# A change to a kernel

A Trainium2 kernel in raw Bass. Each change is traced through the code before it is run; then its result is given, and at the end why.

## The inputs

From the reference program:

~~~python
D_MODEL = 1024
BATCH = 1
SEQ = 512
DEPTH = 1
MEM_LEN = 256
HEAD_DIM = 64
ATTN_WIDTH = D_MODEL // 2
N_Q_HEADS = ATTN_WIDTH // HEAD_DIM
N_KV_HEADS = N_Q_HEADS // 4
Q_PER_KV = N_Q_HEADS // N_KV_HEADS
WINDOW = 128
BLOCK = 128
CONV_CH = D_MODEL // 4
CONV_WIDTH = 31
MEM_WIDTH = D_MODEL // 4
N_MEM_HEADS = MEM_WIDTH // HEAD_DIM
MIX_WIDTH = ATTN_WIDTH + CONV_CH + MEM_WIDTH
ROPE_THETA = 500000.0
ROPE_DIM = HEAD_DIM // 4
D_FF = 256 * math.ceil(8 * D_MODEL / 3 / 256)
EPS = 1e-6
Q_COLS = N_Q_HEADS * HEAD_DIM
KV_COLS = N_KV_HEADS * HEAD_DIM
GLU_COLS = 2 * CONV_CH
MQ_COLS = N_MEM_HEADS * HEAD_DIM
IN_COLS = Q_COLS + 2 * KV_COLS + GLU_COLS + MQ_COLS
SPLITS = [Q_COLS, Q_COLS + KV_COLS, Q_COLS + 2 * KV_COLS, Q_COLS + 2 * KV_COLS + GLU_COLS]
DEPTH_2 = 2
N_MIXERS = 2
N_HEADS = 16
N_KV_HEADS_2 = 4
GROUP = N_HEADS // N_KV_HEADS_2
IDX_HEADS = 8
IDX_DIM = 64
TOPK_MAX = 256
Q_BLOCK = 128
ROPE_THETA_2 = 10000.0
CONV_WIDTH_2 = 3
NORM_EPS = 1e-6
def setup_inputs(seed=0):
    out = dict(first_inputs(seed))
    for name, value in second_inputs(seed + 1).items():
        if name != "x":
            out[name + "_2"] = value
    return out
def setup_inputs(seed=0):
    import zlib
    import numpy as np
    out = dict(_drawn_inputs(seed))
    spreads = {}
    factors = {'g_q': 7.972,
     'g_k': 7.877,
     'sinks': 64.0,
     'b_dw': 3.859,
     'g_conv_ln': 2.918,
     'b_conv_ln': 8.0,
     'g_mem': 8.0,
     'g_mq': 8.0,
     'g_mk': 8.0,
     'norm1_g_2': 4.602,
     'norm2_g_2': 7.299,
     'attn_q_norm_g_2': 8.0,
     'attn_k_norm_g_2': 8.0,
     'idx_k_ln_g_2': 8.0,
     'idx_k_ln_b_2': 8.0}
    for name, (base, spread) in spreads.items():
        noise = np.random.default_rng([zlib.crc32(name.encode()), seed]).standard_normal(out[name].shape)
        drawn = base * np.exp(spread * noise) if base else spread * noise
        out[name] = __import__('jax').numpy.asarray(drawn.astype(out[name].dtype))
    for name, factor in factors.items():
        out[name] = (out[name] * factor).astype(out[name].dtype)
    return out
~~~

## The kernel

This version passes the check below. Parts that the changes do not touch are left out, as marked.

~~~python
import numpy as np
import concourse.bass as bass
from concourse import mybir
F32 = mybir.dt.float32
F32R = mybir.dt.float32r
BF16 = mybir.dt.bfloat16
I32 = mybir.dt.int32
ALU = mybir.AluOpType
ACT = mybir.ActivationFunctionType
AX = mybir.AxisListType
T = 512
NF = 22
NEG = -1.0e30
FLOOR = -3.0e38
KB = 1024
# ... lines 16 to 38 left out
    def matmul(self, out, lhsT, rhs, start, stop):
        n = _free(rhs)
        self.columns = n * lhsT.shape[0] / 128
        return (0.417 if lhsT.dtype == F32R else 1.67) * n + 2
    def transpose(self, out, in_, ident):
        self.columns = 128
        return 54.0
    def activation(self, out, in_, func, bias=0.0, scale=1.0, accum_out=None):
        t = 93 + 0.834 * _free(in_)
        for k in (bias, scale):
            if type(k) is not float:
                t += 93
        return t + (93 if accum_out is not None else 0)
    def tensor_tensor(self, out, in0, in1, op):
        if self.kind == "gp":
            if op == ALU.pow:
                return 630 + 160.0 * _free(in0)
            return 150 + 2.11 * _free(in0)
        return 69 + 1.042 * _free(in0)
    def scalar_tensor_tensor(self, out, in0, scalar, in1, op0, op1):
        return 69 + 1.042 * _free(in0) + (0 if type(scalar) is float else 61)
# ... lines 60 to 85 left out
        self.before = line.last.get(thread)
# ... lines 87 to 98 left out
        self.was, self.board.thread = self.board.thread, self.name
# ... lines 100 to 110 left out
class Line:
# ... lines 112 to 118 left out
    def wait(self, *marks):
        _flat(marks, self.held.setdefault(self.thread(), []))
# ... lines 121 to 128 left out
    def do(self, make, *marks):
        return self.add(make, marks, self.sem, 1)
    def go(self, make, *marks):
        self.add(make, marks, None, 0)
    def dma(self, slot, out, in_, *marks):
        return self.add(lambda e: e.dma_start(out, in_), marks, slot.sem, 16)
    def emit(self, engine):
        seen = {}
        for op in self.order:
# ... lines 138 to 143 left out
            if op.sem is not None:
# ... lines 145 to 155 left out
def arrange(board, slack=100.0):
# ... lines 157 to 185 left out
    while left:
# ... lines 187 to 219 left out
        if op.sem is not None:
# ... lines 221 to 241 left out
def two_blocks(nc, d, out_t, stage=99, dbg=None):
# ... lines 243 to 245 left out
    dv = Line(board, nc.alloc_semaphore("dv"), "dv")
    ac = Line(board, nc.alloc_semaphore("ac"), "ac")
    gp = Line(board, nc.alloc_semaphore("gp"), "gp")
    sp = Line(board, nc.alloc_semaphore("sp"), "sp")
    on = lambda name: Thread(board, name)
    base = (nc.sbuf_base + 63) // 64 * 64
    top = [base]
    def keep(name, shape, dtype):
        n = 4
        for s in shape[1:]:
            n *= s
        at = top[0]
        top[0] += (n + 63) // 64 * 64
        return nc.alloc_sbuf_tensor_at("s_" + name, shape, dtype, offset=at)
    X = keep("x", [128, 8, T], F32)
    n_at = top[0]
    NH = keep("nh", [128, 8, T], F32R)
    NL = keep("nl", [128, 8, T], F32R)
    arena = top[0]
    HH = keep("hh", [128, NF, T], F32R)
    HL = keep("hl", [128, NF, T], F32R)
    NRAW, NSPLIT = 4, 3
    RAW = [keep(f"raw{i}", [128, 1024], F32) for i in range(NRAW)]
    WH = [keep(f"wh{i}", [128, 1024], F32R) for i in range(NSPLIT)]
    WL = [keep(f"wl{i}", [128, 1024], F32R) for i in range(NSPLIT)]
# ... lines 271 to 277 stand in the diff
    MOD = keep("mod", [128, 96], F32)
    ones = keep("ones", [128, 1], F32)
    half = keep("mhalf", [128, 64], F32)
# ... lines 281 to 285 left out
    SS = keep("ss", [128, 80], F32)
    RR = keep("rr", [128, 80], F32)
    small = keep("small", [128, 3, 40], F32)
    newt = keep("newt", [128, 32], F32)
# ... lines 290 to 295 left out
    assert top[0] <= 229344, top[0]
    print('left', 229344 - top[0])
    def vec(name, a=0, n=1):
        s = VEC[name][0] + a
        return V[:, s:s + n]
    ident = C[:, 0:128]
    def at(name, shape, dtype, offset):
        return nc.alloc_sbuf_tensor_at("s_" + name, shape, dtype, offset=offset)
    PS = nc.alloc_psum_tensor("ps", [128, 8, 512], F32)
    free = [[] for _ in range(8)]
    def slot(name):
        return Slot(nc.alloc_semaphore(name))
    m_v = sp.dma(slot("io_v"), V[:, :], d["vec"])
# ... lines 309 to 371 left out
    def prep(number):
        with on("w"):
            split_to(number)
    def split_to(number):
        while len(w_ready) <= number and st["prep"] < len(stream):
# ... lines 377 to 386 left out
            else:
# ... lines 388 to 390 left out
                m1 = ac.do(lambda e, raw=raw, s=s, n=n: e.activation(WH[s][:, 0:n], raw[:, 0:n], ACT.Copy),
                           raw_mark[i], was)
                m2 = lo_on["e"].do(lambda e, raw=raw, s=s, n=n: e.tensor_tensor(
                    WL[s][:, 0:n], raw[:, 0:n], f32r(WH[s][:, 0:n]), ALU.subtract), raw_mark[i], m1, was)
# ... lines 395 to 403 left out
    def mm3(out, a, b, start, stop, mark=False):
        ah, al = a
        bh, bl = b
# ... lines 407 to 412 stand in the diff
    m_ones = dv.do(lambda e: e.memset(ones[:, :], 1.0))
    m_half = dv.do(lambda e: e.memset(half[:, :], -0.5))
# ... lines 415 to 426 left out
    class Norm:
# ... lines 428 to 431 left out
        def add(self, m, mark, src=None):
            src = X[:, m, :] if src is None else src
            if m == 0:
                self.acc = ac.do(lambda e: e.activation(ACC[:, :], src, ACT.Square), mark, *acc_free)
                return
            i, t, was = tt.take()
            sq = ac.do(lambda e: e.activation(t[:, :], src, ACT.Square), mark, was)
# ... lines 439 to 444 left out
        def early(self):
            pe.wait(self.acc, m_ones, free[6])
            for b in range(4):
                pe.go(lambda e, b=b: e.matmul(PS[:, 6, b:b + 1], ACC[:, b * 128:(b + 1) * 128], ones[:, :],
                                              start=b == 0, stop=False))
            self.begun = True
        def finish(self, eps=1e-6, scale=1.0 / 1024):
# ... lines 452 to 463 left out
    acc_free = []
    rc_free = []
    rb_free = []
    rb_reads = []
    def spread(mark):
        pe.wait(mark, m_c, free[7])
# ... lines 470 to 476 left out
        free[7] = [m2]
# ... lines 478 to 485 left out
    n_free = []
    h_free = [[]]
    def project(w, bank, xin, rhs_pair, nk=8, beside=None):
        i, wh, wl, marks = w
        pe.wait(marks, free[bank])
        for k in range(nk):
            pe.wait(xin[k])
# ... lines 493 to 500 left out
    def project2(banks, xin):
        units = [take(NSPLIT - 1), take(NSPLIT - 2)]
        for (i, wh, wl, marks), bank in zip(units, banks):
            pe.wait(marks, free[bank])
        for k in range(8):
            pe.wait(xin[k])
# ... lines 507 to 513 left out
    def ffn(xin, post, rmark_fn, tail, norm, beside={}):
        rmark = None
        hm = []
        was = h_free[0]
# ... lines 518 to 557 left out
        for m in range(8):
            bank = 4 + m % 2
            for a, b in ((0, 8), (8, 15), (15, 22)):
                i, wh, wl, marks = take()
                pe.wait(marks, free[bank])
                for k in range(a, b):
                    pe.wait(hm[k])
# ... lines 565 to 628 left out
    def rope(x, C, S, nf, mark, tables, q=None):
# ... lines 630 to 632 left out
        for k in x.shape[1:]:
            n *= k
        if len(x.shape) == 4:
            form = dict(h=x.shape[2], f=x.shape[3])
            v1 = t1[:, 0:n].rearrange("p (b h f) -> p b h f", **form)
            v2 = t2[:, 0:n].rearrange("p (b h f) -> p b h f", **form)
            f = lambda t: t.unsqueeze(2).to_broadcast([128, x.shape[1], x.shape[2], t.shape[2]])
        else:
            v1 = t1[:, 0:n].rearrange("p (h f) -> p h f", f=x.shape[2])
            v2 = t2[:, 0:n].rearrange("p (h f) -> p h f", f=x.shape[2])
            f = lambda t: t.unsqueeze(1).to_broadcast([128, x.shape[1], t.shape[1]])
        lo, hi = slice(0, nf), slice(nf, 2 * nf)
        a = (q or dv).do(lambda e: e.tensor_tensor(v1, x, f(C), ALU.mult), mark, tables, w1)
        b = dv.do(lambda e: e.tensor_tensor(v2[..., lo], x[..., hi], f(S[..., lo]), ALU.mult), mark, tables, w2)
        c = dv.do(lambda e: e.tensor_tensor(v2[..., hi], x[..., lo], f(S[..., hi]), ALU.mult), mark, tables, w2)
# ... lines 648 to 651 left out
    def rsqrt(y, x, t, *marks, between=lambda: None):
        yi, xi = y.bitcast(I32), x.bitcast(I32)
        a = dv.do(lambda e: e.tensor_scalar(yi, xi, 1, None, ALU.logical_shift_right), *marks)
        a = dv.do(lambda e: e.tensor_scalar(yi, yi, -1.0, float(0x5F3759DF), ALU.mult, ALU.add), a)
        for _ in range(3):
            between()
            a = dv.do(lambda e: e.tensor_tensor(t, y, y, ALU.mult), a)
            between()
            a = dv.do(lambda e: e.scalar_tensor_tensor(t, t, -0.5, x, ALU.mult, ALU.mult), a)
            between()
            a = dv.do(lambda e: e.scalar_tensor_tensor(y, t, 1.5, y, ALU.add, ALU.mult), a)
        return a
    def head_sums(x, ss, n, mark):
        squares, sums = [], []
        for a in range(0, n, 8):
# ... lines 667 to 670 left out
            s = dv.do(lambda e, a=a, k=k, t=t: e.tensor_reduce(
                ss[:, a:a + k], t[:, 0:k * 64].rearrange("p (h f) -> p h f", f=64), AX.X, ALU.add), sq)
            tt.give(i, s)
            squares.append(sq)
            sums.append(s)
        return squares, sums
    def head_inverse(ss, r, n, sums, between=lambda: None):
        m = dv.do(lambda e: e.tensor_scalar(ss[:, 0:n], ss[:, 0:n], 1.0 / 64, 1e-6, ALU.mult, ALU.add), sums)
        return rsqrt(r[:, 0:n], ss[:, 0:n], newt[:, 0:n], m, between=between)
    def head_rms(x, ss, r, n, mark, between=lambda: None):
        return head_inverse(ss, r, n, head_sums(x, ss, n, mark)[1], between)
# ... lines 682 to 689 stand in the diff
            b = dv.do(lambda e: e.tensor_tensor(lo, src, f32r(hi), ALU.subtract), a, was)
        else:
            a = ac.do(lambda e: e.activation(hi, src, ACT.Copy, scale=scale), mark, was)
            b = dv.do(lambda e: e.scalar_tensor_tensor(lo, src, scale, f32r(hi), ALU.mult, ALU.subtract), a, was)
        if bank is not None:
            free[bank] = [b]
        return [a, b]
# ... lines 697 to 710 left out
    def tables1():
        R = ROPE1
        m = angles(0, 8, C[:, 384:392], R[0], R[1])
        m_rope1.extend([m, with_gain(8, R[0], R[1], vec("gq_r", 0, 16), R[2], R[3], m),
                        with_gain(8, R[0], R[1], vec("gk_r", 0, 16), R[4], R[5], m)])
    def tables2():
        R = ROPE2
        m = angles(1, 32, C[:, 392:424], R[0], R[1])
        m_rope2.extend([m, with_gain(32, R[0], R[1], vec("gq2", 0, 64), R[2], R[3], m),
                        with_gain(32, R[0], R[1], vec("gk2", 0, 64), R[4], R[5], m)])
    ffn(list(xin), True, nn.finish, tail1(n2, "g_mix"), n2, {3: tables1, 6: tables2})
    norm = n2
    def finish():
# ... lines 724 to 726 left out
        sp.wait(ends)
# ... lines 728 to 746 left out
    def softmax_rows(P, heads, nk, read, bias, den, rd, marks, extra=None):
        pm = []
        for h in heads:
            pm.append(ac.do(lambda e, h=h: e.activation(P[:, h, nk], read(h)[0], ACT.Exp, bias=bias[:, h:h + 1],
                                                        accum_out=den[:, h:h + 1], **read(h)[1]), marks))
        return pm
    def normalise(P, heads, nk, rd, mark):
        return [gp.do(lambda e, h=h: e.tensor_scalar(P[:, h, nk], P[:, h, nk], rd[:, h:h + 1], 0.0,
# ... lines 755 to 773 left out
                products.pop(0)()
    kraw = at("kraw", [128, 4, 128], F32, arena + 48 * KB)
    qraw = at("qraw", [128, 4, 512], F32, arena + 40 * KB)
# ... lines 777 to 790 stand in the diff
    MVl = at("mvl", [128, 2, 256], F32R, arena + 38 * KB)
    PTh = [at(f"pth{i}", [128, 512], F32R, arena + (40 + 4 * i) * KB) for i in range(4)]
    PTl = [at(f"ptl{i}", [128, 512], F32R, arena + (42 + 4 * i) * KB) for i in range(4)]
    YH = at("yh", [128, 8, T], F32R, arena + 56 * KB)
    YL = at("yl", [128, 8, T], F32R, arena + 72 * KB)
    memh = at("memh", [128, 8, 256], F32R, arena + 56 * KB)
    meml = at("meml", [128, 8, 256], F32R, arena + 72 * KB)
    CACC = at("cacc", [128, 2, T], F32, arena + 64 * KB)
    CACC2 = at("cacc2", [128, T], F32, arena + 68 * KB)
    CTMP = at("ctmp", [128, T], F32, arena + 84 * KB + 512)
    HPAD = at("hpad", [128, 2, 544], F32, arena + 80 * KB)
    PP = [at(f"pp{i}", [128, 8, 256], F32, n_at + 8 * i * KB) for i in range(3)]
    lo_on["e"] = gp
    was = h_free[0]
    xin1 = list(xin)
    blk = lambda b: slice(b * 128, (b + 1) * 128)
# ... lines 807 to 816 left out
    def conv_steps():
        for j, c in taps:
            w = vec("w_dw", c * 31 + j)
            if j == 0:
                conv_m[c] = dv.do(lambda e, c=c, w=w: e.tensor_scalar(
                    CACC[:, c, :], HPAD[:, c, 0:512], w, vec("b_dw", c), ALU.mult, ALU.add), hp[c], pad, was)
# ... lines 823 to 827 left out
    def conv_steps2():
        held = None
        for j in range(NDVE, 31):
            w = vec("w_dw", 31 + j)
# ... lines 832 to 852 left out
        free[gb] = [a]
# ... lines 854 to 857 left out
        free[ab] = [a]
# ... lines 859 to 867 left out
    def mem_steps():
        for m in range(8):
            g = vec("g_mem", m)
            src = memraw[:, m, :]
# ... lines 872 to 883 left out
    def token_major(groups, banks, xpair, xmarks, nblk, cols, per, beside=None, k=0):
        for u in range(groups):
            i, wh, wl, marks = take()
            pe.wait(marks)
            kk = min(per, 8 - k)
            for q in range(kk):
                pe.wait(xmarks[k])
                w = (wh[:, q * cols:(q + 1) * cols], wl[:, q * cols:(q + 1) * cols])
                for b in range(nblk):
                    if k == 0:
                        pe.wait(free[banks[b]])
# ... lines 895 to 916 left out
    with on("k"):
# ... lines 918 to 923 left out
    def mem_norm():
        pe.wait(macc, m_ones, free[6])
# ... lines 926 to 928 left out
        acc_free[:] = [m]
        a = dv.do(lambda e: e.tensor_scalar(SS[:, 64:66], PS[:, 6, 0:2], 1.0 / 1024, 1e-6, ALU.mult, ALU.add), m)
        free[6] = [a]
        m_rmem[:] = [gp.do(lambda e: e.tensor_tensor(RR[:, 64:66], SS[:, 64:66], half[:, 0:2], ALU.pow), a, m_half)]
    with on("mem"):
        mem_norm()
    with on("rmq"):
# ... lines 936 to 938 left out
    n_free[:] = [mq_]
    with on("q"):
        qm = []
        for b in range(4):
            a = ac.do(lambda e, b=b: e.activation(qraw[:, b, :], PS[:, b, :], ACT.Copy, scale=rc[:, b:b + 1]), mq_, was)
# ... lines 944 to 947 left out
    def memb(k, b):
        s = slice(b * 128, (b + 1) * 128)
        return memh[:, k, s], meml[:, k, s]
    with on("q"):
# ... lines 952 to 954 left out
    with on("rq"):
        m_rq = head_inverse(SS[:, 0:32], rq, 32, sums)
# ... lines 957 to 975 stand in the diff
    def mkv_out():
        for b in range(2):
            r = RR[:, 64 + b:65 + b]
            mkm.append(ac.do(lambda e, b=b, r=r: e.activation(mkraw[:, b, :], PS[:, 6 + b, 0:256], ACT.Copy, scale=r),
                             mm_, m_rmem, n_free))
            mvm.append(two_parts(MVh[:, b, :], MVl[:, b, :], PS[:, 6 + b, 256:512], mm_, was, scale=r, bank=6 + b))
    def mk_norm():
        m_rmk = head_rms(mkraw[:, :, :].rearrange("p b n -> p (b n)"), SS[:, 56:64], rmk, 8, mkm)
        m_mk.append(dv.do(lambda e: e.tensor_tensor(mk8, mk8, rmk.unsqueeze(2).to_broadcast([128, 8, 64]),
                                                    ALU.mult), m_rmk))
# ... lines 986 to 993 stand in the diff
    for i in range(3):
        pp.give(i, n_free)
    t_bank = Ring([4, 5])
    o_bank = Ring([6, 7])
    small_free = [[], [], []]
    sinks = vec("sinks", 0, 8)
# ... lines 1000 to 1005 stand in the diff
    s_bank = Ring([0, 1])
    def new_step():
        st_ = Step()
        st_.s, st_.pi, st_.was_p = pp.take()
        st_.P = PP[st_.pi]
        st_.o = st_.s % 3
        st_.small = lambda j, n: small[:, st_.o, 8 * j:8 * j + n]
        st_.ms = {}
        return st_
    def window(n):
        st_ = new_step()
        P = st_.P
        k0 = 0 if n == 0 else (n - 1) * 128
        c0 = 128 if n == 0 else 0
        nk = slice(c0, 256)
        mx, nm, den, rd, sk = (st_.small(j, 8) for j in range(5))
        st_.pm = [None, None]
        def soft(g):
            def f():
                hs = slice(4 * g, 4 * g + 4)
                tops = []
                for i in range(4):
                    e_ = 4 * g + i
                    m = dv.do(lambda e, i=i, e_=e_: e.tensor_tensor_reduce(
                        P[:, e_, nk], PS[:, 2 * g + i // 2, i % 2 * 256 + c0:i % 2 * 256 + 256], C[:, 128 + c0:384],
                        rq[:, n * 8 + 2 * i + g:n * 8 + 2 * i + g + 1], FLOOR, ALU.add, ALU.max, mx[:, e_:e_ + 1]),
                        st_.ms[2 * (i | 1) + g], m_rq8, m_c, st_.was_p, small_free[st_.o])
# ... lines 1033 to 1037 left out
                pm = softmax_rows(P, range(4 * g, 4 * g + 4), nk, lambda h: (P[:, h, nk], {}), nm, den, rd, b)
# ... lines 1039 to 1041 left out
                st_.pm[g] = normalise(P, range(4 * g, 4 * g + 4), nk, rd, c)
                small_free[st_.o] = [small_free[st_.o] if g else None, st_.pm[g][-1]]
            return f
        def score(i):
            def f():
                pe.wait(kT, qT[i])
                for g in range(2):
# ... lines 1049 to 1059 stand in the diff
                if first:
                    st_.ob = o_bank.take()[1]
                bank_t = t_bank.take()[1]
                m = transposes(bank_t, [(P[:, 4 * g + i, c * 128:(c + 1) * 128], i * 128) for i in range(4)], st_.pm[g])
                if g == 1 and last:
                    pp.give(st_.pi, m)
                    p_last.append(m)
                k, kk, pw = pt.take()
                parts = two_parts(PTh[kk][:, :], PTl[kk][:, :], PS[:, bank_t, :], m, pw, bank=bank_t)
                ob = st_.ob
                def product():
                    pe.wait(parts, vm)
                    if first:
                        pe.wait(free[ob])
                    kb = n - 1 + c
                    m = mm3(PS[:, ob, :], (Vh[:, kb, :], Vl[:, kb, :]), (PTh[kk][:, :], PTl[kk][:, :]),
                            first, last, mark=True)
                    pt.give(k, m)
                    if last:
                        rows = slice(64 * g, 64 * g + 64)
                        src = PS[rows, ob, :].rearrange("p (i t) -> p i t", i=4)
                        ym[n].append(two_parts(YH[rows, 0:4, blk(n)], YL[rows, 0:4, blk(n)], src, m, mem_used,
# ... lines 1082 to 1085 left out
        st_.scores = [score(i) for i in range(4)]
        st_.softs = [soft(0), soft(1)]
        st_.turns = [turn(g, c, c == chunks[0], c == chunks[-1]) for g in range(2) for c in chunks]
        return st_
    def memory_step(n):
        st_ = new_step()
# ... lines 1092 to 1094 left out
        nk = slice(0, 256)
        def rest():
# ... lines 1097 to 1099 left out
            a = dv.do(lambda e: e.tensor_reduce(mx, PS[:, b0:b0 + 2, :].rearrange("p a (h k) -> p (a h) k", k=256),
                                                AX.X, ALU.max), list(st_.ms.values()), small_free[st_.o])
            a = dv.do(lambda e: e.scalar_tensor_tensor(pair(nm), pair(mx), -1.0, rgp, ALU.mult, ALU.mult), a, m_rmq8)
            pm = []
            for h in range(4):
                j = h % 2 * 2 + h // 2
                pm.append(ac.do(lambda e, h=h, j=j: e.activation(
                    P[:, h, :], PS[:, b0 + j // 2, j % 2 * 256:j % 2 * 256 + 256], ACT.Exp, bias=nm[:, j:j + 1],
                    scale=r[:, h:h + 1], accum_out=den[:, h:h + 1]), a, st_.was_p))
                free[b0 + j // 2] = [pm[-1]]
            c = dv.do(lambda e: e.reciprocal(rd, den), pm)
            st_.pm = normalise(P, range(4), nk, rd, c)
            small_free[st_.o] = [st_.pm[-1]]
        def score(p):
# ... lines 1114 to 1128 stand in the diff
                if c == 0:
                    st_.ob = o_bank.take()[1]
                    st_.pts = []
                bank_t = t_bank.take()[1]
                m = transposes(bank_t, [(P[:, h, blk(c)], h * 128) for h in range(4)], st_.pm)
                if c == 1:
                    pp.give(st_.pi, m)
                    p_last.append(m)
                k, kk, pw = pt.take()
                parts = two_parts(PTh[kk][:, :], PTl[kk][:, :], PS[:, bank_t, :], m, pw, bank=bank_t)
# ... lines 1139 to 1142 left out
                def product():
                    pe.wait(mvm, free[ob])
                    for p in range(2):
                        for c in range(2):
                            k, kk, parts = pts[c]
                            pe.wait(parts)
                            m = mm3(PS[:, ob, p * 256:p * 256 + 256], (MVh[:, c, blk(p)], MVl[:, c, blk(p)]),
# ... lines 1150 to 1153 left out
                    for g in range(2):
                        rows = slice(64 * g, 64 * g + 64)
                        src = PS[rows, ob, :].rearrange("p (a t) -> p a t", a=2)[:, :, g * 128:g * 128 + 128]
                        ym[4 + n].append(two_parts(YH[rows, 6:8, blk(n)], YL[rows, 6:8, blk(n)], src, m,
# ... lines 1158 to 1160 left out
        st_.scores = [score(0), score(1)]
        st_.softs = [rest]
        st_.turns = [turn(0), turn(1)]
        return st_
    def conv_norm_mean():
        pe.wait(conv_m, m_onesq, free[2])
# ... lines 1167 to 1175 left out
        free[2] = [a]
        return sq
    def conv_norm_var(sq):
        pe.wait(free[2])
# ... lines 1180 to 1187 left out
        free[2] = [a]
        return gp.do(lambda e: e.tensor_tensor(rc[:, :], rv[:, :], half[:, 0:4], ALU.pow), a, rc_free)
    def conv_out(mark):
        pe.wait(mark, m_c, free[3])
# ... lines 1192 to 1204 left out
        free[3] = [a]
# ... lines 1206 to 1209 left out
    def go_through(st_, name):
        for f in st_.scores:
            with on("s" + name):
                f()
        for i, f in enumerate(st_.softs):
            with on(f"x{name}{i}"):
                f()
        for i, f in enumerate(st_.turns):
            g = i * len(st_.softs) // len(st_.turns)
            with on(f"t{name}{g}"):
                f()
            with on(f"p{name}{g}"):
# ... lines 1222 to 1224 left out
    with on("mq"):
# ... lines 1226 to 1231 left out
    with on("mk"):
# ... lines 1233 to 1237 left out
    conv_all.extend(conv_m)
    with on("cn"):
        sq = conv_norm_mean()
        mark = conv_norm_var(sq)
        conv_out(mark)
    for n in range(4):
        go_through(memory_step(n), f"m{n}")
# ... lines 1245 to 1250 stand in the diff
    ymarks.update({k: [ym[4 + n] for n in range(4)] for k in (6, 7)})
    ymarks.update({k: ym_conv for k in (4, 5)})
    def out_projection(A, B, marks, korder, tail, norm):
        for m_ in range(8):
            bank = 4 + m_ % 2
            i, wh, wl, wm = take()
            pe.wait(wm, free[bank])
            for n, k in enumerate(korder):
                if m_ == 7 and n == 7:
                    norm.early()
                pe.wait(marks[k])
                c = k * 128
                mk = mm3(PS[:, bank, :], (wh[:, c:c + 128], wl[:, c:c + 128]), (A[:, k, :], B[:, k, :]),
# ... lines 1264 to 1267 left out
    def tail_add(norm, gname):
        def tail(m, bank, mark):
# ... lines 1270 to 1273 left out
            xin[m] = times_g(m, gname, a, [n_free, p_last])
# ... lines 1275 to 1288 left out
    for l in range(2):
        for k, g in ((1, "n1g"), (4, "n2g")):
            s_ = MOD[:, l * 48 + k * 8:l * 48 + k * 8 + 8]
            m_mod.append(dv.do(lambda e, s_=s_, g=g, l=l: e.scalar_tensor_tensor(
                s_, s_, 1.0, vec(g, l * 8, 8), ALU.add, ALU.mult), m_b))
# ... lines 1294 to 1296 left out
    def modulated(norm, l, half_):
# ... lines 1298 to 1300 left out
        def low(m, i, t, n, h):
            lo = dv.do(lambda e: e.tensor_tensor(NL[:, m, :], t[:, :], f32r(NH[:, m, :]), ALU.subtract),
                       n, h, n_free)
            xin[m] = [h, lo]
            tt.give(i, h, lo)
        for m in range(8):
# ... lines 1307 to 1310 left out
            h = ac.do(lambda e, m=m, t=t, A=A, B=B: e.activation(NH[:, m, :], t[:, :], ACT.Identity,
                                                                 bias=B, scale=A), a, m_mod, n_free)
            n = gp.do(lambda e, t=t, A=A, B=B: e.tensor_scalar(t[:, :], t[:, :], A, B, ALU.mult, ALU.add), a, h, m_mod)
            x_read[m] = [x_read[m], a]
            if late is not None:
# ... lines 1316 to 1318 left out
        free[7] = [a]
    def tail2(norm, l, part, out=False):
        def tail(m, bank, mark):
# ... lines 1322 to 1325 left out
            if norm is not None:
                norm.add(m, a)
                x_read[m] = [norm.acc if m < 7 else norm.last[2]]
        return tail
# ... lines 1330 to 1339 stand in the diff
    MK = at("mk", [128, 1152], BF16, arena + 48 * KB + 4608)
    q2raw = at("q2raw", [128, 2, 4, 512], F32, arena + 56 * KB)
# ... lines 1342 to 1349 stand in the diff
    wiraw = at("wiraw", [128, 4, 8], F32, arena + 86 * KB)
    kih = at("kih", [128, T], F32R, cact_at)
    kil = at("kil", [128, T], F32R, cact_at + 2 * KB)
    OH, OL = NH, NL
    lo_on["e"] = gp
    was = h_free[0]
# ... lines 1356 to 1358 left out
    with on("kk"):
        for b in range(4):
            kim.append(ac.do(lambda e, b=b: e.activation(kiraw[:, b, 0:64], PS[:, 4 + b, 256:320], ACT.Copy),
                             m_kk, was))
            wim.append(ac.do(lambda e, b=b: e.activation(wiraw[:, b, :], PS[:, 4 + b, 320:328], ACT.Copy,
                                                         scale=float(8 ** -0.5 * 64 ** -0.5)), was))
            k2m.append(ac.do(lambda e, b=b: e.activation(k2raw[:, b, :], PS[:, 4 + b, 0:256], ACT.Copy), was))
            free[4 + b] = [k2m[-1]]
    m_qi = token_major(4, (0, 1, 2, 3), nxb, xin, 4, 512, 2)
    with on("ki"):
# ... lines 1369 to 1377 left out
        c = dv.do(lambda e: e.tensor_tensor(ki, ki, full4(s4), ALU.subtract), a)
# ... lines 1379 to 1384 left out
        a = dv.do(lambda e: e.tensor_tensor(ki, ki, over4(vec("ig", 0, 64)), ALU.mult), a, m_v)
        a = dv.do(lambda e: e.tensor_tensor(ki, ki, over4(vec("ib", 0, 64)), ALU.add), a)
        a = rope(kiraw[:, :, 0:64].unsqueeze(2), R[0][:, :, :], R[1][:, :, :], 32, a, m_rope2)
        m_ki = dv.do(lambda e: e.tensor_copy(kiraw[:, :, 64:128], kiraw[:, :, 0:64]), a)
    with on("k2"):
        m_rk2 = head_rms(k2raw[:, :, :].rearrange("p b n -> p (b n)"), SS[:, 0:16], RR[:, 0:16], 16, k2m)
        k16 = k2raw[:, :, :].rearrange("p b (h f) -> p (b h) f", f=64)
        m_k2 = []
        for a_ in range(0, 16, 8):
# ... lines 1394 to 1397 left out
            v4 = k2raw[:, b_:b_ + 2, :].rearrange("p b (h f) -> p b h f", f=64)
            m_k2.append(rope(v4, R[4][:, b_:b_ + 2, :], R[5][:, b_:b_ + 2, :], 32, a, m_rope2))
    qim = []
    for b in range(4):
        with on(f"qi{b}"):
            a = ac.do(lambda e, b=b: e.activation(qiraw[:, b, :], PS[:, b, :], ACT.Copy), m_qi, was)
            free[b] = [a]
            qim.append(rope(qiraw[:, b, :].rearrange("p (h f) -> p h f", f=64), R[0][:, b, :], R[1][:, b, :], 32,
                            a, m_rope2, gp))
    with on("ki"):
# ... lines 1408 to 1427 stand in the diff
    mk_m = {}
    idx_done = []
    it = Ring([at(f"it{i}", [128, T], F32, arena + (40 + 2 * i) * KB) for i in range(4)])
    def index(b):
        nk = (b + 1) * 128
        o = off[b]
# ... lines 1434 to 1444 stand in the diff
                          ms, tw, was)
                free[bank] = [a]
                w = wiraw[:, b, h:h + 1]
                if h == 0:
                    m1 = dv.do(lambda e, t=t, w=w, o=o, nk=nk: e.tensor_scalar(
                        SC[:, o:o + nk - 128], t[:, 0:nk - 128], w, None, ALU.mult), a, wim, was)
                    m2 = dv.do(lambda e, t=t, w=w, o=o, nk=nk: e.scalar_tensor_tensor(
                        SC[:, o + nk - 128:o + nk], t[:, nk - 128:nk], w, C[:, 256:384], ALU.mult, ALU.add), a, m_c)
                    m = [m1, m2]
                else:
                    m = dv.do(lambda e, t=t, w=w, o=o, nk=nk: e.scalar_tensor_tensor(
                        SC[:, o:o + nk], t[:, 0:nk], w, SC[:, o:o + nk], ALU.mult, ALU.add), a, m)
                it.give(i, m)
        i_last.append(ms)
        idx_done.append(m)
        with on(f"top{b}"):
            row = SC[:, o:o + nk]
            e8 = SS[:, 8 * b:8 * b + 8]
            for _ in range(16):
                m = dv.do(lambda e: e.max(e8, row), m, m_k2)
                m = dv.do(lambda e: e.match_replace(row, e8, row, FLOOR), m)
            mk_m[b] = dv.do(lambda e: e.tensor_scalar(MK[:, o:o + nk], row, 0.5 * FLOOR, NEG, ALU.is_gt,
# ... lines 1467 to 1469 left out
    def queries(hf):
# ... lines 1471 to 1473 left out
        for b in range(4):
            with on(f"q{hf}{b}"):
                a = ac.do(lambda e, b=b, hf=hf, banks=banks: e.activation(q2raw[:, hf, b, :], PS[:, banks[b], :],
                                                                          ACT.Copy), mq2, was)
# ... lines 1478 to 1483 left out
        with on(f"q{hf}r"):
# ... lines 1485 to 1494 left out
    n_free[:] = [m_vv]
    v2m = []
# ... lines 1497 to 1502 stand in the diff
        with on(f"qT{c}"):
# ... lines 1504 to 1510 stand in the diff
        pt.give(i, q2_done[i // 2 * 4:i // 2 * 4 + 4])
    pp = Ring([0, 1])
    for i in range(2):
        pp.give(i, ki_done, k2_done, qi_done, idx_done)
# ... lines 1515 to 1528 stand in the diff
        p = g // 2
        s, pi, was_p = pp.take()
        P = P2[pi]
        o = s % 2
        mx, nm, den, rd = (small2[:, o, 4 * j:4 * j + 4] for j in range(4))
        mask = C[:, 256:384] if b == 0 else MK[:, off[b]:off[b] + nk]
        a = []
        for i in range(4):
            col = b * 8 + 2 * i + g % 2
            r = q2r[:, p, col:col + 1]
            m = dv.do(lambda e, i=i, r=r: e.tensor_tensor_reduce(
                P[:, i, 0:nk], PS[:, i, 0:nk], mask, r, FLOOR, ALU.add, ALU.max, mx[:, i:i + 1]),
                ms[i], m_rq2, mk_m.get(b), was_p, small_free[o])
# ... lines 1542 to 1544 left out
        pm = [ac.do(lambda e, i=i: e.activation(P[:, i, 0:nk], P[:, i, 0:nk], ACT.Exp, bias=nm[:, i:i + 1],
                                                accum_out=den[:, i:i + 1]), a) for i in range(4)]
        c = dv.do(lambda e: e.reciprocal(rd, den), pm)
        out = [gp.do(lambda e, i=i: e.tensor_scalar(P[:, i, 0:nk], P[:, i, 0:nk], rd[:, i:i + 1], 0.0,
# ... lines 1549 to 1552 left out
    def values2(b, g, st_):
# ... lines 1554 to 1557 left out
        for c in range(b + 1):
            with on(f"t{b}{g}"):
                tb, bank_t, _ = t_bank.take()
                m = transposes(bank_t, [(P[:, i, blk(c)], i * 128) for i in range(4)], pm)
# ... lines 1562 to 1564 left out
                parts = two_parts(PT2h[kk][:, :], PT2l[kk][:, :], PS[:, bank_t, :], m, pw, bank=bank_t)
            with on(f"p{b}{g}"):
                pe.wait(parts, v2m)
                if c == 0:
                    pe.wait(free[bank_o])
                m = mm3(PS[:, bank_o, :], (v2h[:, c, blk(p)], v2l[:, c, blk(p)]), (PT2h[kk][:, :], PT2l[kk][:, :]),
                        c == 0, c == b, mark=True)
                pt.give(k, m)
        with on(f"p{b}{g}"):
            rows = slice(64 * (g % 2), 64 * (g % 2) + 64)
            src = PS[rows, bank_o, :].rearrange("p (i t) -> p i t", i=4)
            om[b].append(two_parts(OH[rows, 4 * p:4 * p + 4, blk(b)], OL[rows, 4 * p:4 * p + 4, blk(b)], src, m, n_free,
                                   bank=bank_o))
    for b in range(4):
        for g in range(4):
            with on(f"s{b}{g}"):
                ms = scores2(b, g)
# ... lines 1582 to 1587 stand in the diff
    h_free[0] = [m]
    if stage <= 4:
        return finish()
# ... lines 1591 to 1597 left out
    ZH = at("zh", [128, 8, T], F32R, arena)
    ZL = at("zl", [128, 8, T], F32R, arena + 16 * KB)
    ZP = [at(f"zp{i}", [128, 514], F32, arena + (32 + 3 * i) * KB) for i in range(2)]
    was = h_free[0]
# ... lines 1602 to 1604 left out
    for c in range(8):
# ... lines 1606 to 1611 left out
        a = ac.do(lambda e, t=t: e.activation(t[:, :], PS[:, 0, :], ACT.Copy), mc, tw)
        free[0] = [a]
        Z = ZP[c % 2]
        a = dv.do(lambda e, t=t, Z=Z: e.tensor_tensor(Z[:, 2:514], PS[:, 1, :], t[:, :], ALU.mult), a, mu, zfree[c % 2], was)
        free[1] = [a]
        w = [vec("conv_w", c * 3 + j) for j in range(3)]
# ... lines 1618 to 1624 left out
        free[2] = [a]
        zm[c] = two_parts(ZH[:, c, :], ZL[:, c, :], t[:, :], a, was)
# ... lines 1627 to 1644 left out
def layout(inputs, np):
# ... lines 1646 to 1686 left out
    rows = lambda v: np.broadcast_to(v.reshape(1, -1), (128, v.size))
# ... lines 1688 to 1739 left out
~~~

## The check

Each version is built for the chip and then run in the instruction-level simulator with its race detector on. The run must end, and the outputs must be finite and agree with the reference within bounds. A version can fail by a data race, a semaphore race, a deadlock, NaN or inf, wrong values, a read of memory that it has not written, or a refusal by the build. The simulator fills memory that was never written with NaN and refuses most reads of bytes that still belong to an earlier tile. The race detector takes semaphore waits and drains, with what follows from them, as order. Queue order serves between TensorE's matmuls and transposes, except in the row-tile case below; on another engine it does not order a compute instruction's write after an earlier compute instruction's read, whatever the distance. It also counts as data races, when nothing orders them, two engines on one PSUM bank and 32-partition quadrant, reads included; two matmuls from different row tiles of one tiling mode into one bank and quadrant; and two Pool instructions in which different Q7 cores both read or both write the same 16 partitions, the cores being counted from each operand's start partition. A wait on an engine's compute instruction covers its earlier compute instructions. Most reads of SBUF or PSUM bytes last written under another tensor's name are refused, padding included.

## Change 1, to the kernel above

~~~diff
--- before.py
+++ after.py
@@ -271,7 +271,9 @@
     V = keep("vec", [128, NVEC], F32)
     C = keep("cst", [128, NCST], F32)
     tt = Ring([keep(f"t{i}", [128, T], F32) for i in range(4)])
+    acc_at = top[0]
     ACC = keep("acc", [128, T], F32)
+    rb_at = top[0]
     RB = keep("rb", [128, T], F32)
     cact_at = top[0]
     CACT = keep("cact", [128, 1024], F32)
@@ -407,6 +409,12 @@
         pe.go(lambda e: e.matmul(out, ah, bh, start=start, stop=False))
         pe.go(lambda e: e.matmul(out, ah, bl, start=False, stop=False))
         f = lambda e: e.matmul(out, al, bh, start=False, stop=stop)
+        if mark:
+            return pe.do(f)
+        pe.go(f)
+    def mm2(out, s, b, mark=True):
+        pe.go(lambda e: e.matmul(out, s, b[0], start=True, stop=False))
+        f = lambda e: e.matmul(out, s, b[1], start=False, stop=True)
         if mark:
             return pe.do(f)
         pe.go(f)
@@ -682,8 +690,39 @@
     def transposes(bank, parts, *marks):
         pe.wait(list(marks), m_c, free[bank])
         for src, col in parts:
-            m = pe.do(lambda e, src=src, col=col: e.transpose(PS[0:src.shape[1], bank, col:col + 128], src, ident))
+            m = pe.do(lambda e, src=src, col=col: e.transpose(PS[:, bank, col:col + 128], src, ident))
         return m
+    ROWS = (slice(0, 64), slice(64, 128))
+    def stacked(S, bank, mark, was=None, scale=None):
+        out = []
+        for g in range(2):
+            r, o = ROWS[g], ROWS[1 - g]
+            k = 1.0 if scale is None else scale[r, :]
+            a = ac.do(lambda e, g=g, r=r, k=k: e.activation(S[g][r], PS[r, bank, :], ACT.Copy, scale=k), mark, was)
+            if scale is None:
+                b = dv.do(lambda e, g=g, r=r, o=o: e.tensor_tensor(S[g][o], PS[r, bank, :], f32r(S[g][r]),
+                                                                   ALU.subtract), a, was)
+            else:
+                b = dv.do(lambda e, g=g, r=r, o=o, k=k: e.scalar_tensor_tensor(
+                    S[g][o], PS[r, bank, :], k, f32r(S[g][r]), ALU.mult, ALU.subtract), a, was)
+            out += [a, b]
+        free[bank] = [b]
+        return out
+    def doubled(H, L, bank, mark, was=None, scale=None):
+        out = []
+        for g in range(2):
+            r = ROWS[g]
+            src = PS[r, bank, :]
+            if len(H[g].shape) == 3:
+                src = src.rearrange("p (a n) -> p a n", a=2)
+            k = 1.0 if scale is None else scale[r, :]
+            for o in ROWS:
+                a = ac.do(lambda e, g=g, o=o, k=k, src=src: e.activation(H[g][o], src, ACT.Copy, scale=k), mark, was)
+                b = dv.do(lambda e, g=g, o=o, k=k, src=src: e.scalar_tensor_tensor(
+                    L[g][o], src, k, f32r(H[g][o]), ALU.mult, ALU.subtract), a, was)
+                out += [a, b]
+        free[bank] = [b]
+        return out
     def two_parts(hi, lo, src, mark, was=None, scale=None, bank=None):
         if scale is None:
             a = ac.do(lambda e: e.activation(hi, src, ACT.Copy), mark, was)
@@ -777,14 +816,12 @@
     mqraw = at("mqraw", [128, 4, 256], F32, arena + 50 * KB)
     mkraw = at("mkraw", [128, 2, 256], F32, n_at + 24 * KB)
     memraw = at("memraw", [128, 8, 256], F32, arena)
-    qTh = at("qth", [128, 4, T], F32R, arena)
-    qTl = at("qtl", [128, 4, T], F32R, arena + 8 * KB)
-    kTh = at("kth", [128, T], F32R, arena + 16 * KB)
-    kTl = at("ktl", [128, T], F32R, arena + 18 * KB)
-    mqTh = at("mqth", [128, 2, T], F32R, arena + 20 * KB)
-    mqTl = at("mqtl", [128, 2, T], F32R, arena + 24 * KB)
-    mkTh = at("mkth", [128, 2, 256], F32R, arena + 28 * KB)
-    mkTl = at("mktl", [128, 2, 256], F32R, arena + 30 * KB)
+    qS = at("qs", [128, 8, T], F32R, arena)
+    kH = [at(f"kh{g}", [128, T], F32R, arena + (16 + 2 * g) * KB) for g in range(2)]
+    kL = [at("kl0", [128, T], F32R, rb_at), at("kl1", [128, T], F32R, n_at + 30 * KB)]
+    mqS = at("mqs", [128, 4, T], F32R, arena + 20 * KB)
+    mkH = at("mkh", [128, 4, 256], F32R, arena + 28 * KB)
+    mkL = at("mkl", [128, 4, 256], F32R, n_at + 26 * KB)
     Vh = at("vh", [128, 4, 128], F32R, arena + 32 * KB)
     Vl = at("vl", [128, 4, 128], F32R, arena + 34 * KB)
     MVh = at("mvh", [128, 2, 256], F32R, arena + 36 * KB)
@@ -957,19 +994,19 @@
         m_rq8 = dv.do(lambda e: e.tensor_scalar(rq, rq, 0.125, None, ALU.mult), m_rq)
     with on("k"):
         m = transposes(4, [(kraw[:, b, :], b * 128) for b in range(4)], m_k)
+        kT = doubled(kH, kL, 4, m, [was, rb_free, n_free], scale=vec("gk_n"))
         kT_turn = m
-        kT = two_parts(kTh[:, :], kTl[:, :], PS[:, 4, :], m, was, scale=vec("gk_n"), bank=4)
     qT = []
     qwas = [was, mem_m]
     with on("q"):
         for c in range(4):
             m = transposes(c, [(qraw[:, b, blk(c)], b * 128) for b in range(4)], m_q)
-            qT.append(two_parts(qTh[:, c, :], qTl[:, c, :], PS[:, c, :], m, qwas, scale=vec("gq_n"), bank=c))
+            qT.append(stacked([qS[:, 2 * c, :], qS[:, 2 * c + 1, :]], c, m, qwas, scale=vec("gq_n")))
     raw_done = [m]
     mqT, mkT = [], []
     def mq_turn(p):
         m = transposes(4 + p, [(mqraw[:, b, blk(p)], b * 128) for b in range(4)], mqm)
-        mqT.append(two_parts(mqTh[:, p, :], mqTl[:, p, :], PS[:, 4 + p, :], m, was, scale=vec("gmq"), bank=4 + p))
+        mqT.append(stacked([mqS[:, 2 * p, :], mqS[:, 2 * p + 1, :]], 4 + p, m, was, scale=vec("gmq")))
         raw_done.append(m)
     mkm, mvm = [], []
     m_mk = []
@@ -986,8 +1023,8 @@
     def mk_turn():
         bank = t_bank.take()[1]
         m = transposes(bank, [(mkraw[:, b, blk(p)], p * 256 + b * 128) for p in range(2) for b in range(2)], m_mk)
-        mkT.append(two_parts(mkTh[:, :, :], mkTl[:, :, :], PS[:, bank, :].rearrange("p (a n) -> p a n", a=2), m,
-                             was, scale=vec("gmk"), bank=bank))
+        pick = lambda t: [t[:, g:4:2, :] for g in range(2)]
+        mkT.extend(doubled(pick(mkH), pick(mkL), bank, m, [was, n_free], scale=vec("gmk")))
         p_last.append(m)
     pt = Ring([0, 1, 2, 3])
     pp = Ring([0, 1, 2])
@@ -1000,6 +1037,7 @@
     m_ns = dv.do(lambda e: e.tensor_scalar(nsink[:, :], sinks, -1.0, None, ALU.mult), m_v)
     class Step:
         pass
+    kl_last = [None, None, None]
     ym = [[] for _ in range(8)]
     p_last = []
     mem_used = []
@@ -1049,11 +1087,10 @@
                     bank = 2 * g + i // 2
                     if i % 2 == 0:
                         pe.wait(free[bank])
-                    rows = slice(64 * g, 64 * g + 64)
                     a = i % 2 * 256
-                    st_.ms[2 * i + g] = mm3(
-                        PS[:, bank, a + c0:a + 256], (qTh[rows, i, blk(n)], qTl[rows, i, blk(n)]),
-                        (kTh[rows, k0:(n + 1) * 128], kTl[rows, k0:(n + 1) * 128]), True, True, mark=True)
+                    st_.ms[2 * i + g] = mm2(PS[:, bank, a + c0:a + 256], qS[:, 2 * i + g, blk(n)],
+                                            (kH[g][:, k0:(n + 1) * 128], kL[g][:, k0:(n + 1) * 128]))
+                    kl_last[g] = st_.ms[2 * i + g]
             return f
         def turn(g, c, first, last):
             def f():
@@ -1114,15 +1151,14 @@
             def f():
                 if p == 0:
                     st_.b0 = 2 * (s_bank.take()[1])
-                pe.wait(mqT[p], mkT[0])
+                pe.wait(mqT[p], mkT)
                 for g in range(2):
                     bank = st_.b0 + g
                     if p == 0:
                         pe.wait(free[bank])
-                    rows = slice(64 * g, 64 * g + 64)
-                    st_.ms[2 * p + g] = mm3(
-                        PS[:, bank, p * 256:p * 256 + 256], (mqTh[rows, p, blk(n)], mqTl[rows, p, blk(n)]),
-                        (mkTh[rows, p, :], mkTl[rows, p, :]), True, True, mark=True)
+                    st_.ms[2 * p + g] = mm2(PS[:, bank, p * 256:p * 256 + 256], mqS[:, 2 * p + g, blk(n)],
+                                            (mkH[:, 2 * p + g, :], mkL[:, 2 * p + g, :]))
+                    kl_last[2] = st_.ms[2 * p + g]
             return f
         def turn(c):
             def f():
@@ -1245,6 +1281,8 @@
     if dbg:
         ends = [sp.dma(slot("dbg"), dbg["yh"], f32r(YH[:, :, :]), ym, ym_conv)]
         sp.wait(ends)
+    rb_free[:] = [kl_last[0]]
+    p_last.extend(kl_last[1:])
     norm = Norm()
     korder = (0, 1, 2, 3, 6, 7, 4, 5)
     ymarks = {k: [ym[n] for n in range(4)] for k in range(4)}
@@ -1330,10 +1368,9 @@
     if stage <= 3:
         return finish()
     modulated(norm, 0, 0)
-    q2h = at("q2h", [128, 8, T], F32R, arena)
-    q2l = at("q2l", [128, 8, T], F32R, arena + 16 * KB)
-    k2h = at("k2h", [128, 2, T], F32R, arena + 32 * KB)
-    k2l = at("k2l", [128, 2, T], F32R, arena + 36 * KB)
+    q2S = at("q2s_", [128, 16, T], F32R, arena)
+    k2H = [at(f"k2h{g}", [128, T], F32R, arena + (32 + 2 * g) * KB) for g in range(4)]
+    k2L = [at(f"k2l{g}", [128, T], F32R, o) for g, o in enumerate((cact_at, cact_at + 2 * KB, rb_at, acc_at))]
     v2h = at("v2h", [128, 4, 256], F32R, arena + 40 * KB)
     v2l = at("v2l", [128, 4, 256], F32R, arena + 44 * KB)
     SC = at("sc", [128, 1152], F32, arena + 48 * KB)
@@ -1342,8 +1379,7 @@
     PT2h = [at(f"pt2h{i}", [128, 512], F32R, arena + (56 + 4 * i) * KB) for i in range(4)]
     PT2l = [at(f"pt2l{i}", [128, 512], F32R, arena + (58 + 4 * i) * KB) for i in range(4)]
     P2 = [at(f"pp2{i}", [128, 4, 512], F32, arena + (72 + 8 * i) * KB) for i in range(2)]
-    qih = at("qih", [128, 4, T], F32R, arena)
-    qil = at("qil", [128, 4, T], F32R, arena + 8 * KB)
+    qiS = at("qis", [128, 8, T], F32R, arena)
     qiraw = at("qiraw", [128, 4, 512], F32, arena + 72 * KB)
     k2raw = at("k2raw", [128, 4, 256], F32, arena + 80 * KB)
     kiraw = at("kiraw", [128, 4, 128], F32, arena + 84 * KB)
@@ -1408,20 +1444,13 @@
         m = transposes(0, [(kiraw[:, b, :], b * 128) for b in range(4)], m_ki)
         kiT = two_parts(kih[:, :], kil[:, :], PS[:, 0, :], m, mod_marks, bank=0)
         ki_done = m
-    kT2 = []
-    with on("k2"):
-        for p in range(2):
-            bank = 1 + p
-            m = transposes(bank, [(k2raw[:, b, blk(p)], b * 128) for b in range(4)], m_k2)
-            kT2.append(two_parts(k2h[:, p, :], k2l[:, p, :], PS[:, bank, :], m, was, bank=bank))
-        k2_done = m
     qiT = []
     qi_done = []
     for c in range(4):
         with on(f"qiT{c}"):
             bank = (3, 0, 1, 2)[c]
             m = transposes(bank, [(qiraw[:, b, blk(c)], b * 128) for b in range(4)], qim)
-            qiT.append(two_parts(qih[:, c, :], qil[:, c, :], PS[:, bank, :], m, was, bank=bank))
+            qiT.append(stacked([qiS[:, 2 * c, :], qiS[:, 2 * c + 1, :]], bank, m, was))
             qi_done.append(m)
     off = {1: 0, 2: 256, 3: 640}
     i_last = []
@@ -1434,11 +1463,9 @@
         for h in range(8):
             g = h % 2
             bank = g * 2 + h // 2 % 2
-            rows = slice(64 * g, 64 * g + 64)
             with on(f"is{b}"):
                 pe.wait(qiT[h // 2], kiT, free[bank])
-                ms = mm3(PS[:, bank, 0:nk], (qih[rows, h // 2, blk(b)], qil[rows, h // 2, blk(b)]),
-                         (kih[rows, 0:nk], kil[rows, 0:nk]), True, True, mark=True)
+                ms = mm2(PS[:, bank, 0:nk], qiS[:, h, blk(b)], (kih[:, 0:nk], kil[:, 0:nk]))
             with on(f"iv{b}"):
                 i, t, tw = it.take()
                 a = ac.do(lambda e, t=t, bank=bank, nk=nk: e.activation(t[:, 0:nk], PS[:, bank, 0:nk], ACT.Relu),
@@ -1497,6 +1524,13 @@
     for b in range(4):
         with on(f"v{b}"):
             v2m.append(two_parts(v2h[:, b, :], v2l[:, b, :], PS[:, b, 0:256], m_vv, [was, idx_done], bank=b))
+    kT2 = []
+    with on("k2"):
+        for p in range(2):
+            m = transposes(4 + p, [(k2raw[:, b, blk(p)], b * 128) for b in range(4)], m_k2)
+            kT2.append(doubled(k2H[2 * p:2 * p + 2], k2L[2 * p:2 * p + 2], 4 + p, m,
+                               [was, i_last, rb_free, acc_free]))
+        k2_done = m
     qT2 = []
     q2_done = []
     for c in range(8):
@@ -1504,7 +1538,7 @@
             bank = 4 + c % 4
             m = transposes(bank, [(q2raw[:, c // 4, b, blk(c % 4)], b * 128) for b in range(4)],
                            q2m[4 * (c // 4):4 * (c // 4) + 4])
-            qT2.append(two_parts(q2h[:, c, :], q2l[:, c, :], PS[:, bank, :], m, [was, i_last], bank=bank))
+            qT2.append(stacked([q2S[:, 2 * c, :], q2S[:, 2 * c + 1, :]], bank, m, [was, i_last]))
             q2_done.append(m)
     pt = Ring([0, 1, 2, 3])
     for i in range(4):
@@ -1515,14 +1549,13 @@
     small_free = [[], []]
     def scores2(b, g):
         nk = (b + 1) * 128
-        rows = slice(64 * (g % 2), 64 * (g % 2) + 64)
         p = g // 2
         ms = []
         pe.wait(kT2[p])
         for i in range(4):
             pe.wait(qT2[4 * p + i], free[i])
-            ms.append(mm3(PS[:, i, 0:nk], (q2h[rows, 4 * p + i, blk(b)], q2l[rows, 4 * p + i, blk(b)]),
-                          (k2h[rows, p, 0:nk], k2l[rows, p, 0:nk]), True, True, mark=True))
+            ms.append(mm2(PS[:, i, 0:nk], q2S[:, 8 * p + 2 * i + g % 2, blk(b)],
+                          (k2H[g][:, 0:nk], k2L[g][:, 0:nk])))
         return ms
     def softmax2(b, g, ms):
         nk = (b + 1) * 128
@@ -1582,6 +1615,8 @@
             with on(f"x{b}{g}"):
                 cur = softmax2(b, g, ms)
             values2(b, g, cur)
+    rb_free[:] = ms
+    acc_free[:] = ms
     norm = Norm()
     m = out_projection(OH, OL, {k: [om[b] for b in range(4)] for k in range(8)}, tuple(range(8)), tail2(norm, 0, 2), norm)
     n_free[:] = [m]
~~~

### Trace

1. Hunks in order.
 - `acc_at`, `rb_at`: record the offsets of ACC and RB; no bytes move.
 - `mm2`: two matmuls, start on the first and stop on the second.
 - `transposes`: output becomes all 128 partitions. `stacked` writes hi in rows r and lo in the other rows. `doubled` writes hi and lo in both row halves.
 - Block 1 buffers: `qS`, `kH`, `kL` (RB and n_at+30K), `mqS`, `mkH`, `mkL` (n_at+26K).
 - Block 1 producers: `kT`, `qT`, `mqT`, `mkT` on banks 4, 0-3, 4-5 and a t_bank.
 - Block 1 scores use `mm2` and record `kl_last`; `rb_free` is replaced and `p_last` extended before the output projection.
 - Block 2 buffers: `q2S`, `k2H`, `k2L` over CACT, RB and ACC; `qiS`.
 - The k2 transposes move after the v2 evacuation, onto banks 4 and 5. Index scores, q2 and scores2 use the stacked forms.
 - `rb_free` and `acc_free` take the last scores.

2. Arithmetic of `mm2`. For g=0, `qS[:, 2c]` has qh in rows 0-63 and ql in rows 64-127. `kH[0]` holds kh twice and `kL[0]` holds kl twice. The first matmul gives qh·kh + ql·kh, the second adds qh·kl + ql·kl. That contains the three old products plus the tiny ql·kl. For g=1 the halves swap and the sum is the same. Index scores use kih, whose raw copy places columns 0:64 into 64:128, so both halves already match. Values are sound.

3. Indices. Window score reads `qS[:, 2 * i + g]`, written from `2 * c` and `2 * c + 1` for c=i. Memory reads `mqS[:, 2 * p + g]` and `mkH[:, 2 * p + g]`; `t[:, g:4:2, :]` picks 0,2 and 1,3, matching p=0,1. Block 2 reads `8 * p + 2 * i + g % 2`, which equals 2(4p+i)+g%2. `k2H[g]` for g=2p+g' comes from the slice `2 * p:2 * p + 2`. All agree.

4. Space. qS is 8·512·4 = 16 KiB, ending at arena+16K where kH starts; kH takes 16-20, mqS 20-28, mkH 4 KiB 28-32. mkraw is 2 KiB at n_at+24..26, mkL 26-30, kl1 30-32. PP ends at n_at+24K. q2S is 32 KiB at 0-32, k2H 32-40, v2h from 40. CACT holds 4 KiB, so two k2L fit; kih and kil share those bytes, and `i_last` guards their replacement. Nothing overlaps unguarded here.

5. Transposes with a full output: every visible source (`kraw[:, b, :]`, `qraw` blocks, `kiraw[:, b, :]`, P blocks) has 128 columns, so `PS[:, ...]` has the same 128 rows as before.

6. Operands of `stacked`. With a scale, the vector instruction reads `PS[r, bank, :]`, scalar `k = scale[r, :]`, and `f32r(S[g][r])`, writing `S[g][o]`. Both SBUF inputs start at partition 64g; only the output moves. Its two SBUF inputs agree in start partition.

7. Operands of `doubled`. It issues `scalar_tensor_tensor(L[g][o], src, k, f32r(H[g][o]), ALU.mult, ALU.subtract)` with `k = scale[r, :]`. Call for kT: scale is `vec("gk_n")`, an SBUF column of V.
 - g=0, o=0:64: scalar starts at 0, in1 at 0.
 - g=0, o=64:128: scalar V[0:64] starts at 0, in1 `kH[0][64:128]` starts at 64.
 - g=1, o=0:64: scalar starts at 64, in1 at 0.
 - g=1, o=64:128: both at 64.
 Are the middle two legal? The Trainium skill's VectorE page says the compiler back end compares the start partitions of the SBUF inputs of `scalar_tensor_tensor`, with the pointer scalar included, and refuses a mismatch with NCC_IBIR297. The exemption there concerns a scalar in PSUM, and V is in SBUF. The same mismatch occurs in mkT with `vec("gmk")`. In kT2 the scale is None, k is 1.0, and the rule does not bite.

8. PSUM sharing inside `doubled`. For g=0 the order on ScalarE is a0 (o=0:64), a1 (o=64:128); on VectorE b0, b1. b0 waits for a0. a1 has marks `mark, was` only, and reads `PS[0:64, bank]`. Does anything order a1 against b0, which reads the same bank and partitions 0-63? a1 does not wait for b0, and b0 waits only for a0. Two engines can read bank 4, quadrants 0 and 1, together. The PSUM page calls reads against reads on one bank and quadrant a collision, and the check counts it. This is a second fault, and it holds also in kT2. The body of `add` is left out, but the printed marks carry no such edge.

9. The same question for `stacked`: b of g=0 reads rows 0-63 while a of g=1 reads rows 64-127. The quadrants differ, so no conflict. The last b waits for the last a and follows the earlier b on its engine, so `free[bank] = [b]` covers all readers.

10. Lifetimes of the borrowed bytes. kl0 sits in RB, with `rb_free` in its wait; later RB writers see `rb_free[:] = [kl_last[0]]`. kl1 and mkL sit in the NL range and wait on `n_free`; `p_last.extend(kl_last[1:])` feeds tail_add. k2L[3] in ACC waits on `acc_free`, and `acc_free[:] = ms` precedes the next Norm. The last window score for g=0 covers earlier PE ones in the s-threads as far as the printed code shows; the arranger's lines are left out.

11. Banks for the moved k2 turn. Banks 4 and 5 wait on `free[4]`, `free[5]`; then `doubled` resets them, and qT2 c=0,1 wait on that. `k2_done` is assigned before `pp.give` uses it, so P2 over k2raw waits for the transposes.

12. Weighing. Two faults stand: mismatched SBUF input partitions in kT and mkT (step 7), met while building, and the ScalarE/VectorE reads of one bank and quadrant (step 8), met only on running. The first is independent of schedule and comes earlier if the build applies the stated rule. The forecast is a refusal at the build, with the bank conflict as the alternative.

Verdict before the run: the build refuses it (chance of passing: 7 in 100).

### Result

The version failed with a data race.

~~~text
PsumBankConflict: PSUM bank conflict (core 0): DVE READ(ps) and the earlier Activation READ(ps) both use PSUM bank 4, partitions 0-31, and nothing orders them: the earlier instruction is Activation instruction #222 and engine DVE is only synchronized with Activation instructions through #217.
Prior Instruction I-16262 : ACT Activation out=[dt.float32r@s_kh0_107_set+32768:[[512, 64], [1, 512]]] in=[dt.float32@ps_set+2048:[[4096, 64], [1, 512]], 0, dt.float32@s_vec_64_set+253:[[552, 64], [1, 1]], 0] func=ActivationFunctionType.Copy  update:S[ac]++1
Current Instruction I-12705 : DVE TensorScalarPtr wait:S[ac]>=217 out=[dt.float32r@s_kl0_109_set:[[512, 64], [1, 512]]] in=[dt.float32@ps_set+2048:[[4096, 64], [1, 512]], dt.float32@s_vec_64_set+253:[[552, 64], [1, 1]], dt.float32@s_kh0_107_set:[[512, 64], [1, 512]]] op0=AluOpType.mult reverse0=False op1=AluOpType.subtract reverse1=False apply_transpose=False is_tensor_scalar_addr=False is_scalar_tensor_tensor=True is_tensor_tensor_scan=False negate_second_output=False  update:S[dv]++1
~~~

## Trying a fix

Step 8 found this in `doubled`: Activation #222 is a1, writing `kh0` from partition 64; the DVE instruction is b0, waiting only for #217, a0. Both subtractions must wait for both copies. Reading `H[g][r]` also removes step 7's mismatch, in every call.

~~~diff
--- before.py
+++ after.py
@@ -717,9 +717,13 @@
                 src = src.rearrange("p (a n) -> p a n", a=2)
             k = 1.0 if scale is None else scale[r, :]
+            copies = []
             for o in ROWS:
-                a = ac.do(lambda e, g=g, o=o, k=k, src=src: e.activation(H[g][o], src, ACT.Copy, scale=k), mark, was)
-                b = dv.do(lambda e, g=g, o=o, k=k, src=src: e.scalar_tensor_tensor(
-                    L[g][o], src, k, f32r(H[g][o]), ALU.mult, ALU.subtract), a, was)
-                out += [a, b]
+                copies.append(ac.do(lambda e, g=g, o=o, k=k, src=src: e.activation(
+                    H[g][o], src, ACT.Copy, scale=k), mark, was))
+            out += copies
+            for o in ROWS:
+                b = dv.do(lambda e, g=g, r=r, o=o, k=k, src=src: e.scalar_tensor_tensor(
+                    L[g][o], src, k, f32r(H[g][r]), ALU.mult, ALU.subtract), copies, was)
+                out.append(b)
         free[bank] = [b]
         return out
~~~

For each g, both ScalarE reads of its two quadrants finish before VectorE reads them; the other g uses other quadrants. Both halves of `H[g]` hold the same values, so the low parts stay the same, and scalar and `in1` now start together. No buffer or bank is added. The remaining risk is a second fault behind the first, likeliest in the lifetimes of the bytes borrowed from RB and ACC, whose other uses stand partly in left-out lines. Chance of passing: 82 in 100.

The patched version failed with a data race.

~~~text
RaceCondition: Single-core race (core 0)
WRITE(s_newt_84) without proper synchronization with prior op READ(s_newt_84) which is DVE instruction #1032, but this WRITE is only synchronized with DVE instructions through #1031.
Prior Instruction I-13971 : DVE TensorScalarPtr out=[dt.float32@s_q2r_87_set:[[64, 128], [1, 32]]] in=[dt.float32@s_newt_84_set:[[32, 128], [1, 32]], 1.5, dt.float32@s_q2r_87_set:[[64, 128], [1, 32]]] op0=AluOpType.add reverse0=False op1=AluOpType.mult reverse1=False apply_transpose=False is_tensor_scalar_addr=False is_scalar_tensor_tensor=True is_tensor_tensor_scan=False negate_second_output=False  update:S[dv]++1
Current Instruction I-13973 : DVE TensorTensor wait:S[dv]>=903 out=[dt.float32@s_newt_84_set:[[32, 128], [1, 32]]] in=[dt.float32@s_q2r_87_set+32:[[64, 128], [1, 32]], dt.float32@s_q2r_87_set+32:[[64, 128], [1, 32]]] op=AluOpType.mult  update:S[dv]++1
~~~

### A second try, on top of the first

The bank conflict of the first try is gone; a scratch race that it hid now shows. DVE #1032 is the last step of one `rsqrt`, reading `newt` to finish `q2r` columns 0-31. The next write is `tensor_tensor(t, y, y, ALU.mult)` of another `rsqrt`, for columns 32-63. It waits for 903, likely its own bit-trick result, and is synchronized only through #1031. `head_inverse` lends every caller the same `newt`, and `rsqrt` has no mark for its release. On VectorE queue order does not order a write after a read. The change's moved and added waits likely shifted the arranger's order until the two calls met. A repair can hand `newt` on from call to call; inside `rsqrt` it covers every caller.

~~~diff
--- before.py
+++ after.py
@@ -658,5 +658,7 @@
         tt.give(i2, m)
         return m
+    newt_free = []
     def rsqrt(y, x, t, *marks, between=lambda: None):
+        t_was = list(newt_free)
         yi, xi = y.bitcast(I32), x.bitcast(I32)
         a = dv.do(lambda e: e.tensor_scalar(yi, xi, 1, None, ALU.logical_shift_right), *marks)
@@ -664,9 +666,10 @@
         for _ in range(3):
             between()
-            a = dv.do(lambda e: e.tensor_tensor(t, y, y, ALU.mult), a)
+            a = dv.do(lambda e: e.tensor_tensor(t, y, y, ALU.mult), a, t_was)
             between()
             a = dv.do(lambda e: e.scalar_tensor_tensor(t, t, -0.5, x, ALU.mult, ALU.mult), a)
             between()
             a = dv.do(lambda e: e.scalar_tensor_tensor(y, t, 1.5, y, ALU.add, ALU.mult), a)
+        newt_free[:] = [a]
         return a
     def head_sums(x, ss, n, mark):
~~~

Each call's first write of `t` now waits for the previous call's last read, and the chain inside a call orders the rest. The wait points backwards in the code, so it closes no cycle. It also keeps two calls from mixing their values in `newt`. The risk is another scratch whose reuse only the old order protected, such as slices of SS or RR in left-out lines, or a borrowed-byte lifetime; the run got as far as block 2's queries. Chance of passing: 72 in 100.

The patched version passed the check.

The run confirms both repairs together under the check, not on a chip. They cure the faults; calls of `rsqrt` with another `t`, if left-out lines hold any, are ordered without need. The bank conflict belonged to change 1, and the first try removed it. "In every call": `kT2` passes no scale, so it had no mismatch. The arranger's part is a guess at left-out lines. The first try also altered waits, so the runs do not tell whether the conflict hid the race on `newt` or the first try's waits brought the two calls together.

## Why change 1 failed

The check's text and the Trainium skill's PSUM page decide the first fault: two engines may not share a bank and 32-partition quadrant, reads included. Before the change, `two_parts` made one ScalarE read, and its subtraction waited for it. The g=1 reads of `doubled` use rows 64-127, which are other quadrants.

The second rule is the check's own: on an engine other than TensorE, queue order does not order a compute instruction's write after an earlier compute instruction's read. Before the change no printed mark protected `newt`; likely the arranged order happened to. The runs do not show what this reuse would do on a chip.

A chip would be harmed whenever the two bank reads overlap: the PSUM page measured ScalarE-read with VectorE-read raising `PSUM_COLLISION`, with mostly wrong data returned.

The trace in hindsight. Step 8 found the exact pair. The error is in step 12, "The first is independent of schedule and comes earlier if the build applies the stated rule". It let the NCC_IBIR297 refusal of step 7 outrank the race without support that this check's build applies that rule. The simulator ran the kernel and no refusal came. By the VectorE page the compiler back end would refuse the `kT` and `mkT` instructions; here no refusal came.

The printed code does not settle that point. The check's text, however, names the bank conflict, and the marks `a, was` and `mark, was` leave these reads unordered. That made it the firmer forecast.

Step 8's extension to `kT2` follows from the same lines of `doubled`, but no run reported it.

The trace does not treat the reuse of `newt`, which the first try's run showed. That `rsqrt` waits for no release of its scratch could be read from the printed lines; which calls would meet rests on the arranger's left-out lines.

To carry over. When one PSUM source is evacuated several times by ScalarE and VectorE, check that every ScalarE read of a bank and quadrant is ordered against every VectorE read of it, not only each subtraction against its own copy. A refusal that the Trainium skill's VectorE page ascribes to the compiler back end should not outrank a race that the check itself names. Where a change alters an arranged order, check also each shared scratch that no mark releases.
